# A change to a kernel

A Trainium2 kernel in raw Bass. Each change is traced through the code before it is run; then its result is given, and at the end why.

## The inputs

From the reference program:

~~~python
D_MODEL = 2048
BATCH = 1
SEQ = 256
DEPTH = 2
N_MIXERS = 2
PLE_DIM = 256
CONV_K = 31
FFN_CONV_K = 3
D_FF = 5632
DIFF_HEAD_DIM = 128
DIFF_HEADS = D_MODEL // (2 * DIFF_HEAD_DIM)
Q_BLOCK = 128
N_CONV_LAYERS = (DEPTH + 1) // 2
N_ATTN_LAYERS = DEPTH // 2
RMS_EPS = 1e-6
LN_EPS = 1e-5
MASK_VALUE = -1e30
kernel_name = "hybrid_conformer_conv_diff_attn_convffn"
_drawn_inputs = setup_inputs
def setup_inputs(seed: int = 0) -> dict:
    key = jax.random.key(seed)
    ks = jax.random.split(key, 32)
    D, F, dh = D_MODEL, D_FF, DIFF_HEAD_DIM
    na, nb = N_CONV_LAYERS, N_ATTN_LAYERS
    nrm = lambda k, shape, s: jax.random.normal(k, shape, jnp.float32) * s
    gain = lambda k, shape: 1.0 + 0.05 * jax.random.normal(k, shape, jnp.float32)
    return {
        "x": nrm(ks[0], (BATCH, SEQ, D), 1.0),
        "p": nrm(ks[1], (DEPTH, BATCH, SEQ, PLE_DIM), 1.0),
        "pre_mix_g": gain(ks[2], (DEPTH, D)),
        "post_mix_g": gain(ks[3], (DEPTH, D)),
        "conv_w_pw1": nrm(ks[4], (na, D, 2 * D), D ** -0.5),
        "conv_b_pw1": nrm(ks[5], (na, 2 * D), 0.02),
        "conv_w_dw": nrm(ks[6], (na, CONV_K, D), CONV_K ** -0.5),
        "conv_b_dw": nrm(ks[7], (na, D), 0.02),
        "conv_ln_g": gain(ks[8], (na, D)),
        "conv_ln_b": nrm(ks[9], (na, D), 0.02),
        "conv_w_pw2": nrm(ks[10], (na, D, D), D ** -0.5),
        "conv_b_pw2": nrm(ks[11], (na, D), 0.02),
        "attn_w_qkv": nrm(ks[12], (nb, D, 3 * D), D ** -0.5),
        "attn_lambda_q1": nrm(ks[13], (nb, dh), 0.1),
        "attn_lambda_k1": nrm(ks[14], (nb, dh), 0.1),
        "attn_lambda_q2": nrm(ks[15], (nb, dh), 0.1),
        "attn_lambda_k2": nrm(ks[16], (nb, dh), 0.1),
        "attn_subln_g": gain(ks[17], (nb, 2 * dh)),
        "attn_w_o": nrm(ks[18], (nb, D, D), D ** -0.5),
        "pre_ffn_g": gain(ks[19], (DEPTH, D)),
        "post_ffn_g": gain(ks[20], (DEPTH, D)),
        "ffn_w_in": nrm(ks[21], (DEPTH, D, 2 * F), D ** -0.5),
        "ffn_w_dw": nrm(ks[22], (DEPTH, FFN_CONV_K, 2 * F), FFN_CONV_K ** -0.5),
        "ffn_w_out": nrm(ks[23], (DEPTH, F, D), F ** -0.5),
        "ple_pre_g": gain(ks[24], (DEPTH, D)),
        "ple_w_gate": nrm(ks[25], (DEPTH, D, D), D ** -0.5),
        "ple_b_gate": nrm(ks[26], (DEPTH, D), 0.02),
        "ple_w_proj": nrm(ks[27], (DEPTH, PLE_DIM, D), PLE_DIM ** -0.5),
        "ple_post_g": gain(ks[28], (DEPTH, D)),
    }
def setup_inputs(seed=0):
    import zlib
    import numpy as np
    out = dict(_drawn_inputs(seed))
    spreads = {}
    factors = {'attn_lambda_q1': 64.0,
     'attn_lambda_k1': 54.752,
     'attn_subln_g': 2.691,
     'ple_pre_g': 4.48,
     'ple_b_gate': 24.143,
     'attn_lambda_q2': 6.281,
     'attn_lambda_k2': 6.853}
    for name, (base, spread) in spreads.items():
        noise = np.random.default_rng([zlib.crc32(name.encode()), seed]).standard_normal(out[name].shape)
        drawn = base * np.exp(spread * noise) if base else spread * noise
        out[name] = __import__('jax').numpy.asarray(drawn.astype(out[name].dtype))
    for name, factor in factors.items():
        out[name] = (out[name] * factor).astype(out[name].dtype)
    return out
~~~

## The kernel

This version passes the check below. Parts that the changes do not touch are left out, as marked.

~~~python
import math
from contextlib import ExitStack
import concourse.bass as bass
from concourse import mybir
F32 = mybir.dt.float32
F32R = mybir.dt.float32r
ALU = mybir.AluOpType
ACT = mybir.ActivationFunctionType
AX_X = mybir.AxisListType.X
P = 128
RING = 4
UNIT_KT = 2
UNIT_N = 512
PAIR_N = UNIT_N // 2
# ... lines 15 to 17 left out
class Tally:
    def __init__(self, sem):
        self.sem, self.n, self.loop = sem, 0, None
    def mark(self, ins):
        ins.then_inc(self.sem, 1)
        self.n += 1
    def value(self):
        return self.n if self.loop is None else self.loop[0] * self.loop[1] + self.n
    def enter(self, i, per):
        self.loop = (i, per, self.n)
    def leave(self, count):
        _, per, start = self.loop
        assert self.n - start == per, (self.n - start, per)
        self.n, self.loop = start + per * count, None
def plus(i, per, k):
    return k if i is None else i * per + k
def trunk(nc, t, out):
    D = t["x"].shape[2]
    T = t["x"].shape[1]
    FF = t["ffn_w_out"].shape[1]
    DEPTH = t["p"].shape[0]
    PLE = t["p"].shape[3]
    CK = t["conv_w_dw"].shape[1]
    FK = t["ffn_w_dw"].shape[1]
    DH = t["attn_lambda_q1"].shape[1]
    HEADS = D // (2 * DH)
    KT = D // P
    FT = FF // P
    HALVES = T // P
    NC = D // UNIT_N
    UPC = KT // UNIT_KT
    FUPC = FT // UNIT_KT
    PIECES = NC * HALVES
    assert (DH, HALVES, FK, PLE, UPC, FUPC, DEPTH) == (P, 2, 3, 2 * P, 8, 22, 2)
    LAMBDA_INIT = 0.8 - 0.6 * math.exp(-0.3 * 1)
    SCALE = DH ** -0.5
    CH_GLU, CH_FFN, CH_QK = D // PAIR_N, FF // PAIR_N, D // PAIR_N
    ACT_PAIRS = 5
    PE_TAPS = 17
    GRING = 12
    PAIRS = 2 * CH_GLU
    SUMMED = PAIRS - 3
# ... lines 60 to 68 stand in the diff
    made_before, chunks = {}, 0
    for name in place:
        stage = name.rstrip("01")
        if name == "pw2" or stage in ("down", "gate", "proj", "gates", "v", "wo"):
            made_before[name] = chunks
            chunks += {"gate": 1, "gates": NC - 1}.get(stage, NC)
    sets_before = {"up0": 0, "qk": CH_FFN, "up1": CH_FFN + CH_QK}
    ADD = {"mix0": 0, "ffn0": 1, "ple0": 2, "mix1": 3, "ffn1": 4, "ple1": 5}
    LEFT = {"ln": 0, "ffn0": 1, "ple0": 2, "mix1": 3, "attn": 4, "ffn1": 5, "ple1": 6}
    HNORM = {"mix0": 0, "ffn0": 1, "ple0": 2, "mix1": 3, "ffn1": 4, "ple1": 5}
# ... lines 79 to 88 left out
    nbytes = lambda shape: 4 * math.prod(shape[1:])
# ... lines 90 to 94 left out
    x_at = top[0]
# ... lines 96 to 100 left out
    ident = sb("ident", [P, P])
    ones = sb("ones", [P, P])
    p_rows = sb("p_rows", [P, HALVES, PLE])
    p_x = sb("p_x", [P, PLE // P, 2, T], F32R)
    stat = sb("stat", [P, HALVES, NC])
    hstat = sb("hstat", [P, HALVES, NC])
# ... lines 107 to 129 left out
    for layer in range(DEPTH):
# ... lines 131 to 140 left out
    def tenant(at, name, shape, dt=F32):
        assert at % 32 == 0
        return nc.alloc_sbuf_tensor_at(name, shape, dt, offset=at)
# ... lines 144 to 147 left out
    gain = tenant(work, "gain", [P, D])
# ... lines 149 to 156 left out
    vq = tenant(arena + 5 * SLOT, "vq", [P, KT, 2, T])
    wconv = tenant(arena + 13 * SLOT, "wconv", [P, n_of["conv"]])
    diag = tenant(arena + 13 * SLOT + SLOT // 2, "diag", [P, 2, P])
    products = tenant(arena + 16 * SLOT, "products", [P, ACT_PAIRS - 1, 2, T])
    glu = tenant(arena + 18 * SLOT, "glu", [P, 4, T])
    glu_gate = tenant(arena + 19 * SLOT, "glu_gate", [P, 2, T])
    nshift = tenant(arena + 19 * SLOT + SLOT // 2, "nshift", [P, T])
    inv_d = tenant(arena + 19 * SLOT + 3 * SLOT // 4, "inv_d", [P, P])
# ... lines 165 to 170 stand in the diff
    wg = tenant(raw_at, "wg", [P, GRING, UNIT_KT, UNIT_N])
    z = tenant(arena, "z", [P, HALVES, D])
    sig = tenant(arena + 9 * SLOT, "sig", [P, HALVES, UNIT_N])
    bias = tenant(arena + 14 * SLOT, "bias", [P, D])
    qk = tenant(arena, "qk", [P, HEADS, 4, T])
    v_sb = tenant(arena + 8 * SLOT, "v_sb", [P, HALVES, D])
    w_t = tenant(arena + 12 * SLOT, "w_t", [P, HEADS, 3, P])
    lam_rows = tenant(arena + 12 * SLOT, "lam_rows", [P, 4, P])
# ... lines 179 to 183 left out
    with ctx:
        def sem(name):
            return ctx.enter_context(nc.semaphore(name))
        ps = ctx.enter_context(nc.psum_tensor("ps", [P, 8, UNIT_N], F32))
        tiles = ps[:].rearrange("p b (k t) -> p (b k) t", t=T)
# ... lines 189 to 194 left out
        consts_landed = {name: sem(f"consts_landed_{name}") for name in ("first", "second", "pool")}
# ... lines 196 to 204 left out
        hstats_done = sem("hstats_done")
        var_ready = sem("var_ready")
        rstd_ready = sem("rstd_ready")
        hn_ready = sem("hn_ready")
        turned = sem("turned")
        x_hi = sem("x_hi")
# ... lines 211 to 246 left out
        first_tap = sem("first_tap")
        taps_done = sem("taps_done")
        silu_done = sem("silu_done")
        prod_done = sem("prod_done")
        mid_hi = sem("mid_hi")
# ... lines 252 to 257 stand in the diff
        scores_ready = sem("scores_ready")
        max_ready = sem("max_ready")
        exp_done = sem("exp_done")
        wts_ready = sem("wts_ready")
        wts_turned = sem("wts_turned")
        w_t_ready = sem("w_t_ready")
        pv_done = sem("pv_done")
        o_copied = sem("o_copied")
        ostats_done = sem("ostats_done")
        lam_sums = sem("lam_sums")
# ... lines 268 to 273 stand in the diff
            return u + 1
        def is_split(u):
            return u + RING + 1
        def raw_free(u):
            return u + 1
        def piece(n):
            c, half = divmod(n, HALVES)
            return c, half, slice(UNIT_N * c, UNIT_N * (c + 1))
# ... lines 282 to 310 left out
        def _(sp):
# ... lines 312 to 333 left out
            def projection(layer):
                wv = t["ple_w_proj"][layer].rearrange("(k p) n -> p k n", p=P)
                for c in range(NC):
                    u = place[f"proj{layer}"] + c
                    load(None, 0, u, [(raw[:, u % RING, q], wv[:, q, UNIT_N * c:UNIT_N * (c + 1)])
                                      for q in range(UNIT_KT)])
# ... lines 340 to 361 left out
            with sp.Fori(0, NC - 1) as i:
                for n in range(UPC):
                    u = UPC + n
                    load(i, UPC, u, [(raw[:, u % RING, q], wv[:, UNIT_KT * n + q, bass.ds(i * UNIT_N + UNIT_N, UNIT_N)])
                                     for q in range(UNIT_KT)])
            for layer in range(DEPTH):
                if layer == 1:
                    feature_stage("qk", t["attn_w_qkv"][0], 3, CH_QK)
                    token_stage("v", t["attn_w_qkv"][0, :, 2 * D:3 * D], UPC)
# ... lines 371 to 381 stand in the diff
                c, half, columns = piece(n)
                sp.wait_ge(h_updated, PIECES * ADD["ple1"] + n + 1)
                sp.dma_start(rows[:, half, columns], h[:, half, columns]).then_inc(out_stored, 16)
            sp.wait_ge(out_stored, 16 * PIECES)
        @block.gpsimd
        def _(pool):
            nc.gpsimd.memset(ident[:], 0.0).then_inc(pool_consts, 1)
# ... lines 389 to 394 left out
            nc.gpsimd.memset(inv_d[:], 1.0 / D).then_inc(pool_consts, 1)
# ... lines 396 to 399 left out
            def power(dst, src, n):
                powers[0] += 1
                pool.wait_ge(var_ready, powers[0])
                nc.gpsimd.tensor_tensor(dst, src, minus_half[:, 0:n], ALU.pow).then_inc(rstd_ready, 1)
            def load_gain(src):
                pool.dma_start(gain[:], src.partition_broadcast(P)).then_inc(gain_landed, 16)
# ... lines 406 to 416 left out
            for layer in range(DEPTH):
                if layer == 1:
# ... lines 419 to 421 left out
                    pool.wait_ge(h_updated, PIECES * (ADD["ple0"] + 1))
# ... lines 423 to 432 left out
                pool.wait_ge(mid_ready, CH_FFN * (layer + 1) + 1)
                load_gain(t["post_ffn_g"][layer])
                power(rstd[:], meansq[:], HALVES)
                pool.wait_ge(h_updated, PIECES * (ADD[f"ffn{layer}"] + 1))
# ... lines 437 to 444 left out
        def _(act):
# ... lines 446 to 448 left out
            act.sem_inc(hstats_done, 1)
            def split(i, per, first, n):
                for u in range(first, first + n):
                    act.wait_ge(landed[u % RING], plus(i, 32 * per // RING, 32 * (u // RING + 1)))
                    act.wait_ge(units_used, plus(i, per, slot_free(u)))
                    nc.scalar.copy(w_hi[:, u % RING], raw[:, u % RING]).then_inc(hi_split, 1)
            def chunk(i, per, first, post, tail=0, done=0):
                n = UPC - max(tail, 1)
                split(i, per, first + RING + done, n - done)
                post()
                split(i, per, first + RING + n, UPC - tail - n)
            def col(name, k=0):
                return cols[:, bass.ds(k + col_at[name], 1)]
            def h_squares(norm, add=None, pieces=range(PIECES)):
                for n in pieces:
                    c, half, columns = piece(n)
                    if add is None:
                        act.wait_ge(x_landed[c], 16)
                    else:
                        act.wait_ge(h_updated, PIECES * ADD[add] + n + 1)
                    act.wait_ge(hstats_done, PIECES * HNORM[norm] + n + 1)
                    nc.scalar.activation(h_sink[:], h[:, half, columns], ACT.Square,
                                         accum_out=hstat[:, half, c:c + 1]).then_inc(hstats_done, 1)
            def x_high(left, scale, kts=range(KT)):
# ... lines 473 to 479 stand in the diff
                    act.wait_ge(stats_done, k + (half + 1))
                    nc.scalar.activation(y_sink[:], source(half), ACT.Square,
                                         accum_out=stat[:, half, bass.ds(c, 1)]).then_inc(stats_done, 1)
            def new_h(add, left, scale, first):
                x_high(left, scale, range(KT // 2))
                h_squares(left, add, range(PIECES // 2))
                x_high(left, scale, range(KT // 2, KT))
                split(None, 0, first + RING, 2)
                h_squares(left, add, range(PIECES // 2, PIECES))
                split(None, 0, first + RING + 2, 2)
# ... lines 490 to 506 left out
            def gate_of(p):
# ... lines 508 to 515 left out
                nc.scalar.activation(glu_gate[:, q], source, ACT.Sigmoid, bias=col("conv_b_pw1", KT + p)).then_inc(gates_ready, 1)
# ... lines 517 to 539 left out
            for p in range(PAIRS):
                gate_of(p)
                first_taps(p)
                if p == 2:
                    square(0)
                    square(1)
                    for n in range(PE_TAPS):
                        nc.scalar.activation(tap_diag[:, n], ident[:], ACT.Copy,
                                             scale=wconv[:, (CK - PE_TAPS + n) * KT + PAIRS - 1:(CK - PE_TAPS + n) * KT + PAIRS]).then_inc(diags_made, 1)
# ... lines 549 to 560 left out
            for g in range(KT // 2):
                act.wait_ge(scaled, g + 1)
                for kt in range(2 * g, 2 * g + 2):
                    nc.scalar.activation(vq[:, kt, 0], vq[:, kt, 0], ACT.Silu, bias=col("conv_ln_b", kt),
                                         scale=col("conv_ln_g", kt)).then_inc(silu_ln, 1)
                act.wait_ge(silu_ln, 2 * g + 2)
                nc.scalar.copy(x[:, 2 * g:2 * g + 2, 0], vq[:, 2 * g:2 * g + 2, 0]).then_inc(x_hi, 2)
            def token_stage(name, add, biases=False, done=0):
                def post(i, c):
                    end = place[name] + UPC * (c + 1 if i is None else 1 + peeled)
                    def made(half):
                        if biases:
                            act.wait_ge(biased, c * HALVES + (half + 1))
# ... lines 574 to 582 left out
            for layer in range(DEPTH):
# ... lines 584 to 649 left out
                nc.scalar.copy(p_x[:, :, 0], tiles[:, 14:16]).then_inc(p_hi, 1)
                keep_rstd((3, 5)[layer])
                def up_chunk(i, c, s):
# ... lines 653 to 657 left out
                    act.wait_ge(mid_ready, c + (layer * CH_FFN + 1))
# ... lines 659 to 661 left out
                    for f in range(4):
                        ins = nc.scalar.activation(acc[:, f], ext[:, f, 0:T], ACT.Copy,
                                                   scale=col(f"ffn_tap{layer}0", c * 2 + (f if f < 2 else FT + f - 2)))
                    ins.then_inc(first_tap, 1)
                    ahead(1)
                    act.wait_ge(taps_done, c + (layer * CH_FFN + 1))
                    nc.scalar.activation(sil[:], acc[:, 0:2], ACT.Silu).then_inc(silu_done, 1)
                    ahead(2)
                    act.wait_ge(prod_done, c + (layer * CH_FFN + 1))
                    nc.scalar.copy(mid[:, bass.ds(c * 2, 2), 0], prod[:]).then_inc(mid_hi, 1)
# ... lines 672 to 675 left out
                def down_chunk(i, c, cc, last):
                    per, first = 2 * FUPC, place[f"down{layer}"] + FUPC * (c if i is None else cc)
                    split(i, per, first + 2 * RING, FUPC - RING - 1)
                    y_squares(c * HALVES + PIECES * ADD[f"ffn{layer}"], lambda half: ps[:, c * HALVES + half], c,
                              lambda half: wait_chunk(act, f"down{layer}", c, half, plus(i, per, used(first + FUPC))))
                    split(i, per, first + FUPC + RING - 1, 1 if last else 1 + RING)
                with act.Fori(0, NC // 2 - 1) as i:
                    for cc in range(2):
# ... lines 684 to 690 stand in the diff
                        nc.scalar.activation(sig[:, half], sig[:, half], ACT.Sigmoid).then_inc(sig_done, 1)
                def squares(c):
                    y_squares(c * HALVES + PIECES * ADD[f"ple{layer}"],
                              lambda half: z[:, half, bass.ds(c * UNIT_N, UNIT_N)], c,
# ... lines 695 to 714 stand in the diff
                if last:
                    gate(None, NC - 1, tail=RING)
        @block.vector
        def _(dve):
            dve.sem_inc(split_done, RING)
            dve.sem_inc(set_free, 2)
            dve.sem_inc(mid_ready, 1)
            step = Tally(dve_step)
            stats = [0]
            def split(i, per, first, n):
                for u in range(first, first + n):
                    dve.wait_ge(hi_split, plus(i, per, u + 1))
                    dve.wait_ge(units_used, plus(i, per, slot_free(u)))
                    nc.vector.tensor_tensor(w_lo[:, u % RING], raw[:, u % RING], w_hi[:, u % RING].bitcast(F32),
                                            ALU.subtract).then_inc(split_done, 1)
            def chunk(i, first, post, last=False, done=0):
                split(i, UPC, first + RING + done, UPC - 1 - done)
                post()
                if not last:
                    split(i, UPC, first + RING + UPC - 1, 1)
            def col(name, k=0):
                return cols[:, bass.ds(k + col_at[name], 1)]
            def inverse_root(partial, count):
                stats[0] += 1
                step.mark(nc.vector.tensor_reduce(ssum[:], partial[:], AX_X, ALU.add))
                dve.wait_ge(dve_step, step.value())
                nc.vector.tensor_scalar(meansq[:], ssum[:], 1.0 / count, RMS_EPS, ALU.mult, ALU.add).then_inc(var_ready, 1)
            def x_low(left, scale, kts=range(KT)):
# ... lines 743 to 757 stand in the diff
                    nc.vector.scalar_tensor_tensor(h[:, half, columns], source(c, half), rstd[:, half:half + 1],
                                                   h[:, half, columns], ALU.mult, ALU.add).then_inc(h_updated, 1)
            def new_h(source, left, scale, first):
                dve.wait_ge(dve_step, step.value())
                dve.wait_ge(rstd_ready, stats[0])
                residual(source, range(PIECES // 2))
                x_low(left, scale, range(KT // 2))
                split(None, 0, first + RING - 1, 1)
                residual(source, range(PIECES // 2, PIECES))
                x_low(left, scale, range(KT // 2, KT))
                split(None, 0, first + RING, 2)
                dve.wait_ge(hstats_done, PIECES * (HNORM[left] + 1) + 1)
                inverse_root(hstat, D)
                split(None, 0, first + RING + 2, 2)
                dve.wait_ge(rstd_ready, stats[0])
            def diagonals(source):
                for half in range(HALVES):
                    nc.vector.tensor_scalar(diag[:, half], ident[:], source(half), None, ALU.mult).then_inc(diag_ready, 1)
# ... lines 776 to 778 left out
            def add_bias(c, made, product, dst, scale=None):
                for half in range(HALVES):
                    made(half)
                    rows = bias[:, bass.ds(c * UNIT_N, UNIT_N)]
                    if scale is None:
                        ins = nc.vector.tensor_tensor(dst(half), product(half), rows, ALU.add)
                    else:
                        ins = nc.vector.scalar_tensor_tensor(dst(half), product(half), scale(half), rows, ALU.mult, ALU.add)
                    ins.then_inc(biased, 1)
            def banks(c, half):
# ... lines 789 to 791 left out
            for kt in range(KT):
                if kt % 2 == 0:
                    dve.wait_ge(x_turned, kt // 2 + 1)
                nc.vector.tensor_scalar(x32[:, kt], tiles[:, KT // 2 + kt % (KT // 2)], col("pre_mix_g", kt), None,
                                        ALU.mult).then_inc(x32_ready, 1)
            dve.wait_ge(hstats_done, PIECES * (HNORM["mix0"] + 1) + 1)
            inverse_root(hstat, D)
            dve.wait_ge(rstd_ready, stats[0])
# ... lines 800 to 802 left out
            def unscaled(p):
                wait_pair(dve, p)
                for f in (p, 2 + p):
                    ins = nc.vector.tensor_tensor(glu[:, f], ps[:, f, 0:T], rstd_all[:], ALU.mult)
                ins.then_inc(glu_scaled, 1)
            unscaled(0)
            for g in range(KT // 2):
                two = slice(2 * g, 2 * g + 2)
                nc.vector.tensor_tensor(xn[:, two], x32[:, two], rstd_tiles[:, 0:2], ALU.mult).then_inc(xn_ready, 2)
            dve.wait_ge(cols_ready, len(groups))
            nc.vector.tensor_scalar(lam[:, 6:8], cols[:, col_at["attn_subln_g"]:col_at["attn_subln_g"] + 2],
                                    1.0 - LAMBDA_INIT, None, ALU.mult).then_inc(pads_clear, 1)
            def gated(p):
# ... lines 816 to 818 left out
                nc.vector.scalar_tensor_tensor(u_ext[:, p, PAD:], a, col("conv_b_pw1", p), glu_gate[:, q],
                                               ALU.add, ALU.mult).then_inc(glu_done, 1)
            def convolve(p, taps):
# ... lines 822 to 826 left out
                for n, tap in enumerate(taps):
                    a = n % 2
                    if made[a] is not None:
                        dve.wait_ge(dve_step, made[a])
# ... lines 831 to 835 left out
                    if (n + 1) % each == 0 and 1 <= k < ACT_PAIRS - 1:
# ... lines 837 to 839 left out
                        nc.vector.tensor_tensor(sums, sums, products[:, k], ALU.add).then_inc(products_added, 1)
                dve.wait_ge(dve_step, step.value())
                dve.wait_ge(products_added, (ACT_PAIRS - 1) * p + ACT_PAIRS - 2)
            def join(p):
                both = acc2[:, p % 2]
                nc.vector.tensor_tensor(both, both, products[:, 0], ALU.add).then_inc(products_added, 1)
                dve.wait_ge(products_added, (ACT_PAIRS - 1) * (p + 1))
                if p == PAIRS - 1:
                    dve.wait_ge(pe_taps, 1)
                    step.mark(nc.vector.tensor_tensor(both[:, 0], ps[:, 6, 0:T], both[:, 0], ALU.add))
                    dve.wait_ge(dve_step, step.value())
                nc.vector.tensor_tensor(vq[:, p, 0], both[:, 0], both[:, 1], ALU.add).then_inc(v_done, 1)
            def add_up(p):
                if 1 <= p < SUMMED:
# ... lines 854 to 856 left out
                    nc.vector.tensor_tensor(vq_sum[:], vq[:, p], vq[:, 0] if p == 1 else vq_sum[:], ALU.add).then_inc(v_summed, 1)
            for p in range(PAIRS):
# ... lines 859 to 863 left out
                if p == 2:
                    dve.wait_ge(shift_ready, 1)
                    dve.wait_ge(v_done, 2)
                    nc.vector.tensor_tensor(vq[:, 0:2, 0], vq[:, 0:2, 0], nshift[:].unsqueeze(1).to_broadcast([P, 2, T]),
                                            ALU.add).then_inc(v_shifted, 1)
# ... lines 869 to 876 left out
            scale = ps[:, 7, 0:T].unsqueeze(1).to_broadcast([P, 2, T])
            def center(groups_of_two):
                for g in groups_of_two:
                    part = vq[:, 2 * g:2 * g + 2, 0]
                    nc.vector.tensor_tensor(part, part, mean, ALU.subtract).then_inc(centered, 1)
            def scale_up(g):
                dve.wait_ge(centered, g + 1)
                part = vq[:, 2 * g:2 * g + 2, 0]
                nc.vector.tensor_tensor(part, part, scale, ALU.mult).then_inc(scaled, 1)
            def low_of(g):
                tiles_of = slice(2 * g, 2 * g + 2)
                dve.wait_ge(x_hi, KT * LEFT["ln"] + 2 * (g + 1))
# ... lines 889 to 895 left out
            dve.wait_ge(dve_step, step.value())
            step.mark(nc.vector.tensor_tensor(ssum[:], ssum[:], ssum[:], ALU.mult))
            dve.wait_ge(dve_step, step.value())
            nc.vector.scalar_tensor_tensor(meansq[:], ps[:, 3:5, 0:1].rearrange("p a b -> p (a b)"), LN_EPS, ssum[:],
                                           ALU.add, ALU.subtract).then_inc(var_ready, 1)
# ... lines 901 to 946 left out
            for layer in range(DEPTH):
                if layer == 1:
                    new_h(z_pieces, "mix1", lambda kt: col("pre_mix_g", KT + kt), place["qk"])
                    rstd_diagonals()
                    def qk_chunk(i, c, s, last):
# ... lines 952 to 957 left out
                        dve.wait_ge(dve_step, step.value())
                        nc.vector.tensor_tensor(qk[:, c], qk[:, c], rstd_tiles, ALU.mult).then_inc(set_free, 1)
# ... lines 960 to 968 left out
                    for k in range(2):
                        nc.vector.tensor_tensor_reduce(lam_rows[:, 2 * k], lam_rows[:, 2 * k], lam_rows[:, 2 * k + 1], 1.0, 0.0,
                                                       ALU.mult, ALU.add, lam[:, k:k + 1]).then_inc(lam_sums, 1)
# ... lines 972 to 974 left out
                    dve.wait_ge(dve_step, step.value())
                    step.mark(nc.vector.tensor_scalar(lam[:, 5:6], lam[:, 4:5], -LAMBDA_INIT, None, ALU.add))
                    qk_chunk(None, CH_QK - 1, 1, True)
                    def maxima(a):
# ... lines 979 to 984 left out
                        dve.wait_ge(dve_step, step.value())
                        step.mark(nc.vector.tensor_reduce(nmax[:, b], score[:, b, :, 0:n], AX_X, ALU.max))
                        dve.wait_ge(dve_step, step.value())
                        nc.vector.tensor_scalar(nmax[:, b], nmax[:, b], -1.0, None, ALU.mult).then_inc(max_ready, 1)
                    def weights(a):
# ... lines 990 to 992 left out
                        dve.wait_ge(dve_step, step.value())
# ... lines 994 to 997 left out
                        dve.wait_ge(dve_step, step.value())
                        nc.vector.scalar_tensor_tensor(wts[:, b, 0:n], probs[:, 1, 0:n], coef[:, b, 1:2], wts[:, b, 0:n],
                                                       ALU.mult, ALU.add).then_inc(wts_ready, 1)
# ... lines 1001 to 1005 left out
                    def head_means(c):
# ... lines 1007 to 1009 left out
                        nc.vector.tensor_scalar(omean[:, mine], ostat[:, mine], 1.0 / (2 * DH), RMS_EPS, ALU.mult, ALU.add).then_inc(var_ready, 1)
                    def head_norm(c):
                        dve.wait_ge(rstd_ready, stats[0])
                        dve.wait_ge(o_copied, BPC * (c + 1))
                        for half in range(HALVES):
                            part = hn[:, half, UNIT_N * c:UNIT_N * (c + 1)].rearrange("p (a e) -> p a e", e=2 * DH)
                            nc.vector.tensor_tensor(part, part, orstd[:, 2 * c:2 * c + 2, half].unsqueeze(2).to_broadcast([P, 2, 2 * DH]),
                                                    ALU.mult).then_inc(hn_ready, 1)
# ... lines 1018 to 1051 left out
                def up_chunk(i, c, s):
# ... lines 1053 to 1056 left out
                    def taps(tap):
                        for f in range(4):
                            ins = nc.vector.scalar_tensor_tensor(
# ... lines 1060 to 1065 left out
                    part = ext[:, :, FK - 1:]
                    step.mark(nc.vector.tensor_tensor(part, ps[:, 4 * s:4 * s + 4, 0:T], part, ALU.add))
                    dve.wait_ge(dve_step, step.value())
                    nc.vector.tensor_tensor(part, part, rstd_tiles, ALU.mult).then_inc(set_free, 1)
# ... lines 1070 to 1072 left out
                    dve.wait_ge(dve_step, step.value())
# ... lines 1074 to 1076 left out
                    nc.vector.tensor_tensor(prod[:], sil[:], acc[:, 2:4], ALU.mult).then_inc(prod_done, 1)
# ... lines 1078 to 1082 left out
                dve.wait_ge(rstd_all_ready, (2, 4)[layer])
                with dve.Fori(0, CH_FFN // 2) as i:
                    step.enter(i, 4)
                    for s in range(2):
                        up_chunk(i, i * 2 + s, s)
                    step.leave(CH_FFN // 2)
# ... lines 1089 to 1106 stand in the diff
                            wait_chunk(dve, f"gate{layer}", 0, half, used(place[f"gate{layer}"] + UPC))
                        else:
                            end = place[f"gates{layer}"] + UPC * (c if i is None else 1)
                            wait_chunk(dve, f"gates{layer}", c - 1, half, plus(i, UPC, used(end)))
                    if i is not None or c:
# ... lines 1112 to 1118 stand in the diff
                        nc.vector.tensor_tensor(part, part, sig[:, half], ALU.mult).then_inc(z_done, 1)
                    times_gain(c * HALVES + PIECES * ADD[f"ple{layer}"], c,
                               lambda half: z[:, half, bass.ds(c * UNIT_N, UNIT_N)], i is None and c == NC - 1)
# ... lines 1122 to 1130 stand in the diff
                    step.leave(NC - 2)
                if not last:
                    chunk(None, place[f"gates{layer}"] + UPC * (NC - 2), lambda: gate_post(None, NC - 1), True)
                else:
                    split(None, 0, place[f"gates{layer}"] + UPC * (NC - 2) + RING, UPC - RING)
                    gate_post(None, NC - 1)
                    dve.wait_ge(dve_step, step.value())
                    dve.wait_ge(rstd_ready, stats[0])
                    residual(z_pieces, range(PIECES))
        @block.tensor
        def _(pe):
            pe.sem_inc(units_used, RING)
            mm = nc.tensor.matmul
            def turn(n_before, chunks):
                for c in chunks:
                    pe.wait_ge(hn_ready, n_before + HALVES * (c + 1))
                    for half in range(HALVES):
                        for kt in range(4 * c, 4 * c + 4):
# ... lines 1149 to 1154 stand in the diff
                        kt += 4 * c
                        if n == 0:
# ... lines 1157 to 1163 stand in the diff
                for half in range(HALVES):
                    ins = mm(ps[:, bank, P * half:P * (half + 1)], ones[:], diag[:, half], start=True, stop=True)
                ins.then_inc(spread, 1)
            def feature_chunk(i, per, name, s, c, left, n, between=None):
                def product(j, blocks):
                    u = place[name] + n * UPC + j
# ... lines 1170 to 1181 left out
                if i is None and n == 0:
                    early = 2
                    pe.wait_ge(x_ready, KT * LEFT[left] + 4)
                    for j in range(early):
                        product(j, (0, 1))
                for j in range(UPC):
                    if i is None and n == 0:
                        pe.wait_ge(x_ready, KT * LEFT[left] + max(2 * j + 2, KT // 2))
# ... lines 1190 to 1198 left out
            def token_unit(u, bank, kts, operand, start, stop):
                for half in range(HALVES):
                    for q, kt in enumerate(kts):
                        hi, lo = (operand[:, kt, a, P * half:P * (half + 1)] for a in range(2))
                        first, last = start and q == 0, stop and q == UNIT_KT - 1
                        mm(bank(half), hi, w_hi[:, u % RING, q], start=first, stop=False)
                        mm(bank(half), hi, w_lo[:, u % RING, q], start=False, stop=False)
                        ins = mm(bank(half), lo, w_hi[:, u % RING, q], start=False, stop=last)
                    if stop and half == 0:
                        ins.then_inc(half_made, 1)
                ins.then_inc(units_used, 1)
            def token_chunk(i, first, bank, left=None, between=lambda j: None, start_with=4):
                for j in range(UPC):
                    u = first + j
                    if left is not None:
                        pe.wait_ge(x_ready, KT * LEFT[left] + max(2 * j + 2, start_with))
                    pe.wait_ge(split_done, plus(i, UPC, is_split(u)))
                    token_unit(u, bank, (2 * j, 2 * j + 1), x, j == 0, j == UPC - 1)
                    between(j)
# ... lines 1218 to 1317 left out
            for layer in range(DEPTH):
# ... lines 1319 to 1403 left out
                feature_stage(f"up{layer}", f"ffn{layer}", CH_FFN, embedding_rows)
                with pe.Fori(0, NC // 2) as i:
                    for cc in range(2):
                        for j in range(FUPC):
                            u = place[f"down{layer}"] + cc * FUPC + j
                            if cc == 0:
# ... lines 1410 to 1425 stand in the diff
        "conv_ln_b", "conv_w_pw2", "conv_b_pw2", "attn_w_qkv", "attn_lambda_q1", "attn_lambda_k1",
        "attn_lambda_q2", "attn_lambda_k2", "attn_subln_g", "attn_w_o", "pre_ffn_g", "post_ffn_g", "ffn_w_in",
        "ffn_w_dw", "ffn_w_out", "ple_pre_g", "ple_w_gate", "ple_b_gate", "ple_w_proj", "ple_post_g"]
def kernel(**inputs):
    import numpy as np
# ... lines 1431 to 1442 left out
~~~

## The check

Each version is built for the chip and then run in the instruction-level simulator with its race detector on. The run must end, and the outputs must be finite and agree with the reference within bounds. A version can fail by a data race, a semaphore race, a deadlock, NaN or inf, wrong values, a read of memory that it has not written, or a refusal by the build. The simulator fills memory that was never written with NaN and refuses most reads of bytes that still belong to an earlier tile.

## Change 1, to the kernel above

~~~diff
--- before.py
+++ after.py
@@ -60,9 +60,9 @@
     SLOT_OF = (6, 10, 7, 11, 0, 4, 8, 1, 2, 3, 5, 9)
     place, UNITS = {}, 0
     for name, units in (("pw2", NC * UPC),
-                        ("up0", CH_FFN * UPC), ("down0", NC * FUPC), ("gate0", UPC), ("proj0", NC), ("gates0", (NC - 1) * UPC),
+                        ("up0", CH_FFN * UPC), ("down0", NC * FUPC), ("proj0", NC), ("gate0", UPC), ("gates0", (NC - 1) * UPC),
                         ("qk", CH_QK * UPC), ("v", NC * UPC), ("wo", NC * UPC),
-                        ("up1", CH_FFN * UPC), ("down1", NC * FUPC), ("gate1", UPC), ("proj1", NC), ("gates1", (NC - 1) * UPC)):
+                        ("up1", CH_FFN * UPC), ("down1", NC * FUPC), ("proj1", NC), ("gate1", UPC), ("gates1", (NC - 1) * UPC)):
         place[name] = UNITS
         UNITS += units
         assert units % RING == 0
@@ -165,6 +165,7 @@
     inv_p = tenant(arena + 19 * SLOT + 7 * SLOT // 8, "inv_p", [P, P])
     acc2 = tenant(arena + 20 * SLOT + SLOT // 2, "acc2", [P, 2, 2, T])
     vq_sum = tenant(arena + 21 * SLOT + SLOT // 2, "vq_sum", [P, 2, T])
+    y_kept = tenant(x_at + nbytes([P, KT, T]), "y_kept", [P, PIECES, UNIT_N])
     x32 = tenant(x_at, "x32", [P, KT, T])
     xn = tenant(x_at + nbytes([P, KT, T]), "xn", [P, KT, T])
     tap_diag = tenant(x_at, "tap_diag", [P, PE_TAPS, P])
@@ -252,6 +253,7 @@
         mid_ready = sem("mid_ready")
         biased = sem("biased")
         proj_ready = sem("proj_ready")
+        y_moved = sem("y_moved")
         sig_done = sem("sig_done")
         z_done = sem("z_done")
         v_ready = sem("v_ready")
@@ -268,6 +270,8 @@
         lam_exps = sem("lam_exps")
         dve_step = sem("dve_step")
         out_stored = sem("out_stored")
+        def turned_at(left, kt):
+            return (12, 0, 12, 4)[kt // 4] + kt % 4 if left in ("ple0", "ple1") else kt
         def used(u):
             return u + RING
         def slot_free(u):
@@ -371,11 +375,11 @@
                     token_stage("wo", t["attn_w_o"][0], UPC)
                 feature_stage(f"up{layer}", t["ffn_w_in"][layer], 2, CH_FFN)
                 token_stage(f"down{layer}", t["ffn_w_out"][layer], FUPC, 2)
+                projection(layer)
                 wv = t["ple_w_gate"][layer].rearrange("(k p) n -> p k n", p=P)
                 for j in range(UPC):
                     u = place[f"gate{layer}"] + j
                     load(None, 0, u, [(raw[:, u % RING, q], wv[:, UNIT_KT * j + q, 0:UNIT_N]) for q in range(UNIT_KT)])
-                projection(layer)
                 token_stage(f"gates{layer}", t["ple_w_gate"][layer][:, UNIT_N:], UPC)
             rows = out[0].rearrange("(h p) n -> p h n", p=P)
             for n in range(PIECES):
@@ -473,7 +477,7 @@
                 for kt in kts:
                     if kt % 4 == 0:
                         act.wait_ge(turned, PIECES * (LEFT[left] - 1) + kt // 2 + 2)
-                    nc.scalar.activation(x[:, kt, 0], tiles[:, kt], ACT.Copy, scale=scale(kt)).then_inc(x_hi, 1)
+                    nc.scalar.activation(x[:, kt, 0], tiles[:, turned_at(left, kt)], ACT.Copy, scale=scale(kt)).then_inc(x_hi, 1)
             def y_squares(k, source, c, made):
                 for half in range(HALVES):
                     made(half)
@@ -684,7 +688,6 @@
                         down_chunk(i, i * 2 + cc, cc, False)
                 down_chunk(None, NC - 2, 0, False)
                 down_chunk(None, NC - 1, 1, True)
-                new_h(f"ffn{layer}", f"ple{layer}", lambda kt: col("ple_pre_g", layer * KT + kt), place[f"gate{layer}"])
                 def sigmoid(c):
                     for half in range(HALVES):
                         act.wait_ge(biased, c * HALVES + (HALVES * NC * (layer + 1) + half + 1))
@@ -695,20 +698,34 @@
                               lambda half: act.wait_ge(z_done, c * HALVES + (PIECES * layer + half + 1)))
                 def project(c):
                     act.wait_ge(units_used, used(place[f"proj{layer}"] + c + 1))
-                    b = (2 * c + 2) % (2 * NC)
+                    b = 2 + 2 * (c % 2)
                     nc.scalar.copy(z[:, :, UNIT_N * c:UNIT_N * (c + 1)], ps[:, b:b + 2]).then_inc(proj_ready, 1)
+                gain_of = lambda kt: col("ple_pre_g", layer * KT + kt)
+                first = place[f"gate{layer}"]
+                split(None, 0, first, 1)
+                project(0)
+                split(None, 0, first + 1, 1)
+                x_high(f"ple{layer}", gain_of, range(0, 4))
+                project(1)
+                x_high(f"ple{layer}", gain_of, range(4, 8))
+                h_squares(f"ple{layer}", f"ffn{layer}", range(0, 4))
+                split(None, 0, first + 2, 1)
+                project(2)
+                split(None, 0, first + 3, 1)
+                project(3)
+                x_high(f"ple{layer}", gain_of, range(8, KT))
+                split(None, 0, first + RING, 2)
+                h_squares(f"ple{layer}", f"ffn{layer}", range(4, PIECES))
+                split(None, 0, first + RING + 2, 2)
                 def gate(i, c, tail=0):
                     def post():
                         sigmoid(c)
                         squares(c)
                     chunk(i, UPC, place[f"gates{layer}"] + (0 if i is not None else UPC * (c - 1)), post, tail)
-                split(None, 0, place[f"gate{layer}"] + 2 * RING, RING)
-                sigmoid(0)
-                for c in range(NC):
-                    project(c)
-                    split(None, 0, place[f"gate{layer}"] + 3 * RING + c, 1)
-                    if c == 0:
-                        squares(0)
+                def first_post():
+                    sigmoid(0)
+                    squares(0)
+                chunk(None, 0, first, first_post, done=RING)
                 last = layer + 1 == DEPTH
                 with act.Fori(0, NC - 1 - last) as i:
                     gate(i, i + 1)
@@ -743,15 +760,18 @@
                 for kt in kts:
                     if kt % 2 == 0:
                         dve.wait_ge(x_hi, KT * LEFT[left] + kt + 2)
-                    nc.vector.scalar_tensor_tensor(x[:, kt, 1], tiles[:, kt], scale(kt), x[:, kt, 0].bitcast(F32),
+                    nc.vector.scalar_tensor_tensor(x[:, kt, 1], tiles[:, turned_at(left, kt)], scale(kt), x[:, kt, 0].bitcast(F32),
                                                    ALU.mult, ALU.subtract).then_inc(x_ready, 1)
-            def times_gain(k, c, piece_of, last=False):
+            def times_gain(k, c, piece_of, last=False, kept=None):
                 for half in range(HALVES):
                     dve.wait_ge(stats_done, k + (half + 2))
                     if last and half == HALVES - 1:
                         inverse_root(stat, D)
                     part = piece_of(half)
-                    step.mark(nc.vector.tensor_tensor(part, part, gain[:, bass.ds(c * UNIT_N, UNIT_N)], ALU.mult))
+                    if kept is None:
+                        step.mark(nc.vector.tensor_tensor(part, part, gain[:, bass.ds(c * UNIT_N, UNIT_N)], ALU.mult))
+                    else:
+                        nc.vector.tensor_tensor(kept(half), part, gain[:, bass.ds(c * UNIT_N, UNIT_N)], ALU.mult).then_inc(y_moved, 1)
             def residual(source, pieces):
                 for n in pieces:
                     c, half, columns = piece(n)
@@ -1089,18 +1109,35 @@
                 def down_chunk(i, c, cc, last):
                     per, first = 2 * FUPC, place[f"down{layer}"] + FUPC * (c if i is None else cc)
                     split(i, per, first + 2 * RING, FUPC - RING - 1)
-                    times_gain(c * HALVES + PIECES * ADD[f"ffn{layer}"], c, lambda half: ps[:, c * HALVES + half], last)
+                    times_gain(c * HALVES + PIECES * ADD[f"ffn{layer}"], c, lambda half: ps[:, c * HALVES + half], last,
+                               lambda half: y_kept[:, bass.ds(c * HALVES + half, 1)].rearrange("p a n -> p (a n)"))
                     if not last:
                         split(i, per, first + FUPC + RING - 1, 1 + RING)
                 dve.wait_ge(gain_landed, 16 * (ADD[f"ffn{layer}"] + 1))
                 with dve.Fori(0, NC // 2 - 1) as i:
-                    step.enter(i, 2 * HALVES)
                     for cc in range(2):
                         down_chunk(i, i * 2 + cc, cc, False)
-                    step.leave(NC // 2 - 1)
                 down_chunk(None, NC - 2, 0, False)
                 down_chunk(None, NC - 1, 1, True)
-                new_h(banks, f"ple{layer}", lambda kt: col("ple_pre_g", layer * KT + kt), place[f"gate{layer}"])
+                left, first = f"ple{layer}", place[f"gate{layer}"]
+                gain_of = lambda kt: col("ple_pre_g", layer * KT + kt)
+                kept = lambda c, half: y_kept[:, c * HALVES + half]
+                dve.wait_ge(dve_step, step.value())
+                dve.wait_ge(y_moved, PIECES * (layer + 1))
+                dve.wait_ge(rstd_ready, stats[0])
+                residual(kept, range(PIECES // 2))
+                split(None, 0, first, 1)
+                x_low(left, gain_of, range(0, 4))
+                split(None, 0, first + 1, 1)
+                x_low(left, gain_of, range(4, 8))
+                residual(kept, range(PIECES // 2, PIECES))
+                split(None, 0, first + 2, 2)
+                x_low(left, gain_of, range(8, KT))
+                split(None, 0, first + RING, 2)
+                dve.wait_ge(hstats_done, PIECES * (HNORM[left] + 1) + 1)
+                inverse_root(hstat, D)
+                split(None, 0, first + RING + 2, 2)
+                dve.wait_ge(rstd_ready, stats[0])
                 def gate_post(i, c):
                     def made(half):
                         if i is None and not c:
@@ -1112,7 +1149,7 @@
                         dve.wait_ge(z_done, c * HALVES + PIECES * layer)
                     add_bias(c, made, lambda half: ps[:, c * HALVES + half], lambda half: sig[:, half],
                              lambda half: rstd[:, half:half + 1])
-                    dve.wait_ge(proj_ready, NC * layer + (NC if i is not None or c else 1))
+                    dve.wait_ge(proj_ready, NC * (layer + 1))
                     for half in range(HALVES):
                         dve.wait_ge(sig_done, c * HALVES + (PIECES * layer + half + 1))
                         part = z[:, half, bass.ds(c * UNIT_N, UNIT_N)]
@@ -1122,9 +1159,7 @@
                 last = layer + 1 == DEPTH
                 dve.wait_ge(bias_landed, 16 * (layer + 2))
                 dve.wait_ge(gain_landed, 16 * (ADD[f"ple{layer}"] + 1))
-                split(None, 0, place[f"gate{layer}"] + 2 * RING, RING)
-                gate_post(None, 0)
-                split(None, 0, place[f"gate{layer}"] + 3 * RING, RING)
+                chunk(None, first, lambda: gate_post(None, 0), done=RING)
                 with dve.Fori(0, NC - 2) as i:
                     step.enter(i, HALVES)
                     chunk(i, place[f"gates{layer}"], lambda: gate_post(i, i + 1))
@@ -1149,6 +1184,7 @@
                             ins = nc.tensor.transpose(tiles[:, kt, P * half:P * (half + 1)], hn[:, half, P * kt:P * (kt + 1)], ident[:])
                     ins.then_inc(turned, HALVES)
             def turn_h(add, chunks):
+                left = {"ffn0": "ple0", "ffn1": "ple1"}.get(add)
                 for c in chunks:
                     for n in range(4 * HALVES):
                         half, kt = (0, n) if n < 4 else (1, n - 4)
@@ -1157,7 +1193,7 @@
                             pe.wait_ge(h_updated, PIECES * ADD[add] + HALVES * c + 1)
                         if n == 2:
                             pe.wait_ge(h_updated, PIECES * ADD[add] + HALVES * (c + 1))
-                        ins = nc.tensor.transpose(tiles[:, kt, P * half:P * (half + 1)], h[:, half, P * kt:P * (kt + 1)], ident[:])
+                        ins = nc.tensor.transpose(tiles[:, turned_at(left, kt), P * half:P * (half + 1)], h[:, half, P * kt:P * (kt + 1)], ident[:])
                     ins.then_inc(turned, HALVES)
             def spread_statistic(bank, n):
                 pe.wait_ge(diag_ready, 2 * n)
@@ -1410,16 +1446,25 @@
                                 pe.wait_ge(mid_ready, CH_FFN * layer + j + 2)
                             pe.wait_ge(split_done, i * (2 * FUPC) + is_split(u))
                             token_unit(u, lambda half: ps[:, i * 4 + (2 * cc + half)], (2 * j, 2 * j + 1), mid, j == 0, j == FUPC - 1)
-                turn_h(f"ffn{layer}", range(NC // 2))
-                token_chunk(None, place[f"gate{layer}"], lambda half: ps[:, half], f"ple{layer}",
-                            lambda j: turn_h(f"ffn{layer}", range(NC // 2, NC)) if j == 1 else None)
-                for c in range(NC):
+                def project(c):
                     u = place[f"proj{layer}"] + c
                     pe.wait_ge(split_done, is_split(u))
-                    if c == NC - 1:
-                        pe.wait_ge(biased, HALVES * NC * (layer + 1) + HALVES)
-                    token_unit(u, lambda half: ps[:, (2 * c + 2) % (2 * NC) + half], (0, 1), p_x, True, True)
-                pe.wait_ge(proj_ready, NC * layer + NC - 1)
+                    if c < 2:
+                        pe.wait_ge(y_moved, PIECES * layer + 2 * c + 4)
+                    else:
+                        pe.wait_ge(proj_ready, NC * layer + c - 1)
+                    token_unit(u, lambda half: ps[:, 2 + 2 * (c % 2) + half], (0, 1), p_x, True, True)
+                project(0)
+                project(1)
+                turn_h(f"ffn{layer}", range(NC // 2))
+                project(2)
+                project(3)
+                def rest_of_h(j):
+                    if j == 0:
+                        pe.wait_ge(proj_ready, NC * layer + 3)
+                        turn_h(f"ffn{layer}", range(NC // 2, NC))
+                token_chunk(None, place[f"gate{layer}"], lambda half: ps[:, half], f"ple{layer}", rest_of_h, start_with=KT // 2)
+                pe.wait_ge(proj_ready, NC * (layer + 1))
                 with pe.Fori(0, NC - 1) as i:
                     token_chunk(i, place[f"gates{layer}"], lambda half: ps[:, (i + 1) * HALVES + half])
 _INS = ["x", "p", "pre_mix_g", "post_mix_g", "conv_w_pw1", "conv_b_pw1", "conv_w_dw", "conv_b_dw", "conv_ln_g",
~~~

### Trace

1. The diff, hunk by hunk:
 - `place`: `proj` now precedes `gate` in both layers.
 - `y_kept` [P, 8, 512] at `x_at` + 16384.
 - Semaphore `y_moved`, and `turned_at`, which remaps transpose tiles for ple0/ple1.
 - SP: `projection(layer)` is loaded before the gate units.
 - ACT: `x_high` uses `turned_at`; `new_h` is inlined with projections interleaved; projection banks are 2-3 and 4-5; gate chunk with `done=RING`.
 - DVE: `x_low` uses `turned_at`; `times_gain` may write `y_kept` and increment `y_moved`; `new_h` is inlined with new splits; the `proj_ready` wait is NC*(layer+1); the gate chunk is rewritten.
 - PE: `turn_h` is remapped; projections run before and between the turns; `rest_of_h` and `start_with=KT // 2` are added.

2. Does `y_kept` collide with x? x holds two 256-column fp32 planes per kt, 2048 bytes, so piece n of `y_kept` shares bytes with x[:, 8+n]. `x_high` at kt=8 waits for `turned` base+6. That needs chunk 2 turned, hence `h_updated` at 6 pieces, and pieces 0-3 have been read. At kt=12 it waits for base+8, after all eight residuals. The first write to `y_kept` follows `stats_done` for down chunk 0, which comes after the up matmuls in PE order. The overlay is ordered, given x at `x_at` as x32/xn suggest.

3. Operands of the new multiply: output SBUF, inputs one PSUM bank and gain in SBUF. One PSUM input on VectorE is allowed. The reader waits for `dve.wait_ge(y_moved, PIECES * (layer + 1))`: 8 in layer 0, 16 in layer 1. Each layer gives 8 increments.

4. The Tally: with `kept` set, `times_gain` makes no `step.mark` inside the down loop, so removing `step.enter(i, 2 * HALVES)` and `step.leave` keeps the count consistent.

5. PSUM banks. Project(0) writes banks 2-3 after `y_moved` reaches 4, and project(1) banks 4-5 after 6. Project(2) waits for `proj_ready` 1 and project(3) for 2. The turns put kt 0-3 in banks 6-7, kt 4-7 in banks 0-1, kt 8-11 in banks 6-7 and kt 12-15 in banks 2-3. The gate product opens banks 0-1 only after `x_ready` base+8, when ACT and DVE have both read kt 0-7. `rest_of_h` reuses banks 6-7 after that same wait, and banks 2-3 after `proj_ready` 3, when project(2) has been copied. These reuses close.

6. ACT split coverage. Let F = down+66, the first unit of the last down chunk. The units after down start at F+22: proj0..proj3 are F+22..F+25, and gate0 is F+26. ACT `down_chunk` with last splits F+8..F+24 (17 units), then `split(i, per, first + FUPC + RING - 1, 1 if last else 1 + RING)` adds F+25. The new block continues with gate0, 1, 2, 3, then 4-5 and 6-7. `chunk(..., done=RING)` gives gate 8-10, then 11. ACT is complete.

7. DVE split coverage. The same first line splits F+8..F+24, so proj0, proj1 and proj2. The second call is guarded by `if not last:`, so F+25 is not split there. Who splits F+25? The old `new_h` did, through `split(None, 0, first + RING - 1, 1)`: with old gate0 = F+22 this is exactly F+25, and its next calls gave F+26..F+29. The new block's first call is `split(None, 0, first, 1)` with first = gate0 = F+26. The rest are first+1, first+2..3, first+4..5, first+6..7, then the chunk with +8..+10 and +11. No DVE call covers F+25, which is proj3. The diff and its context show this stretch without a gap.

8. Effect on counts. `split_done` is seeded with RING=4 and PE waits for `is_split(u)` = u+5. After proj2 is split the count is 4 + proj3. Project(3) needs proj3+5, one more, and the next increment comes from gate0's split. Project(3) therefore passes late and multiplies hi by `w_lo[:, u % RING]`, which still holds the residue of the down unit four places earlier. That is initialised and ordered, so neither NaN nor a race, only wrong low parts.

9. Does it hang at once? With lag 1, unit u waits for the split of u+1. DVE's split of u+1 needs `units_used` >= u+2, meaning unit u-3 is used, so the ring gives room. Gate0 needs gate1's split, which follows x_low(0..4) and needs only turned chunk 0. Gate3 needs gate4's split, after x_low of 8..15; its turns are issued after gate0's unit. Gate7 needs gate8's split, made before `gate_post`. SP's `raw_free(u)` = u+1, if that is its test on `split_done`, now needs u-3 split, still reachable. Layer 0 can continue on the printed lines; the attention splits are partly left out.

10. Layer 1 misses its own proj3, giving lag 2. Project(2) then waits for gate0's split, available after the first residuals; project(3) waits for gate1's, which needs x_low(0..4) only. Gate0 waits for gate2's split, whose slot needs proj2 used. Progress is still possible here.

11. End of the kernel. With U units in all, `split_done` can reach at most 4 + U - 2 = U+2. The last unit U-1 needs U+4 and unit U-2 needs U+3. The DVE tail `split(None, 0, place[...] + UPC * (NC - 2) + RING, UPC - RING)` stops at the last unit, and nothing printed adds more. PE blocks before the last two units; `half_made` and `units_used` never arrive; `gate_post(None, NC - 1)` waits, the ple1 `h_updated` never comes, and SP never stores.

12. Could a race be reported first? `split_done` has only DVE as writer, and the shortfall makes every wait stricter. Raw slot reuse for gate3 stays ordered behind ACT's read of proj3, since gate0's DVE split waited for `hi_split` >= gate0+1. Slot 3 of `w_lo` is rewritten for gate3 only after `units_used` shows proj3 consumed. No race emerges.

13. Weighing: the DVE split of proj3 is dropped in each layer, certain on every schedule. Its wrong values are never compared, because the permanent shortfall in `split_done` stops PE at the latest on the final two units. The forecast is a hang.

Verdict before the run: it deadlocks (chance of passing: 4 in 100).

### Result

The version deadlocked.

~~~text
DeadlockException: Deadlock detected!
simulate(): machine quiescent with 34 timeline(s) still parked — deadlock:
  core 0 I-14784: parked on SemWait { wait: SyncWait { sync_type: semaphore, id: 106, ant_name: Some("split_done"), wait_mode: sem_ge_reg, wait_value: None, wait_reg: Some("PE_tmp_14781") }, receive_overhead_ns: 29 }
  core 0 I-2477: parked on SemWait { wait: SyncWait { sync_type: semaphore, id: 136, ant_name: Some("h_updated"), wait_mode: sem_ge_imm, wait_value: Some(41), wait_reg: None }, receive_overhead_ns: 0 }
  core 0 I-2577: parked on SemWait { wait: SyncWait { sync_type: semaphore, id: 125, ant_name: Some("var_ready"), wait_mode: sem_ge_imm, wait_value: Some(17), wait_reg: None }, receive_overhead_ns: 35 }
  core 0 I-5229: parked on SemWait { wait: SyncWait { sync_type: 
~~~

## Trying a fix

Steps 7 and 11 found it: DVE never splits F+25 (proj3) in either layer, so `split_done` stays two short. It is what the `PE_tmp_14781` wait needs. `h_updated` 41 = 8*5+1 is SP's unmet ple1 wait; `var_ready` 17 is likely Pool's. The message is cut there.

~~~diff
--- before.py
+++ after.py
@@ -1127,5 +1127,5 @@
                 dve.wait_ge(rstd_ready, stats[0])
                 residual(kept, range(PIECES // 2))
-                split(None, 0, first, 1)
+                split(None, 0, first - 1, 2)
                 x_low(left, gain_of, range(0, 4))
                 split(None, 0, first + 1, 1)
~~~

`first - 1` is proj3, so the call now splits proj3 and gate0, and VectorE covers every unit once in order. The proj3 split waits only for its hi copy and for the last down unit, both reachable before project(0) matters. `split_done` gains one per layer and its last waits can pass. The risk is a race or a value fault at the earlier loads and projections that the shortfall masked; the bank and overlay orders hold on the printed lines. Chance of passing: 88 in 100.

The patched version passed the check.

The run confirms that one more vector split per layer ends the deadlock, and that the banks, the overlay and the values hold in the simulator; the patched version was not run on a chip. The patch cures the fault and keeps the whole reorder. Splitting `proj` 3 in `down_chunk`, as ACT does, is another place, which was not run. That the patched split waits only for the last down unit and the hi copy can be read from the printed code: `slot_free(u)` is u + 1 and `units_used` starts at RING, so `proj` 3 needs the unit four places before it to be used.

## Why change 1 failed

A count in a shared ring has to receive one increment for every unit, because each consumer waits for a total and not for a named unit. Before the change the vector engine's `new_h` met this: its `split(None, 0, first + RING - 1, 1)` took up exactly the first unit after those that the last `down_chunk` splits, and the later calls went on from there. The code's counts decide the case, so a chip would hang too (not run there). The Trainium skill's hang-debugging page lists unsatisfiable semaphore waits among the causes.

The trace in hindsight. The forecast was right, by the real cause. Step 7 decided it, with step 6 for the scalar engine, and step 11 turned it into the end count. The result settles the doubt left in steps 9 and 10, whether layer 1's lag of 2 stops the kernel earlier: the `h_updated` wait for 41 shows SP past all its loads. Step 9 guessed that SP's left-out test uses `raw_free` on `split_done`; the verdict did not need it. Step 8's stale `w_lo` for `proj` 3 follows from the code but was never compared, since the failing version stored nothing. The patched version does not have it, and its pass bears out the bank and overlay orders of steps 2 and 5 in the simulator.

To carry over. When stages of a shared ring are reordered and a helper is inlined, list each engine's split ranges as absolute unit numbers across the seam, and compare the total increments with the last unit's wait.
